# A change to a kernel

A Trainium2 kernel in Tile for eight cores. Each change is traced through the code before it is run; then its result is given, and at the end why.

## The inputs

From the reference program:

~~~python
D_MODEL = 1024
BATCH = 1
SEQ = 2048
DEPTH = 2
HGRN_HEADS = 4
HGRN_KEY = 128
HGRN_VAL = 128
HGRN_KW = HGRN_HEADS * HGRN_KEY
HGRN_VW = HGRN_HEADS * HGRN_VAL
HGRN_CHUNK = 64
POOL_WINDOWS = (2, 4, 8, 16)
POOL_GROUP = 128
POOL_WIDTH = POOL_GROUP * len(POOL_WINDOWS)
FOX_HEADS = 16
FOX_HEAD_DIM = 64
FOX_WIDTH = FOX_HEADS * FOX_HEAD_DIM
FOX_BLOCK = 128
EVEN_IN = 2 * HGRN_KW + 2 * HGRN_VW + 2 * POOL_WIDTH
EVEN_MIX = HGRN_VW + POOL_WIDTH
ODD_IN = 4 * FOX_WIDTH + FOX_HEADS
N_EVEN = (DEPTH + 1) // 2
N_ODD = DEPTH // 2
EPS = 1e-6
kernel_name = 'hybrid_hgrn2_pool_fox_adaln'
_drawn_inputs = setup_float32
def setup_float32(seed: int = 0) -> dict:
    key = jax.random.key(0)
    ks = jax.random.split(key, 16)
    nrm = jax.random.normal
    f32 = jnp.float32
    return {
        'x': nrm(ks[0], (BATCH, SEQ, D_MODEL), f32),
        'c': nrm(ks[1], (BATCH, D_MODEL), f32),
        'norm_g': 1.0 + 0.05 * nrm(ks[2], (DEPTH, D_MODEL), f32),
        'ada_w': 0.5 * D_MODEL ** -0.5 * nrm(ks[3], (DEPTH, D_MODEL, 3 * D_MODEL), f32),
        'ada_b': 0.02 * nrm(ks[4], (DEPTH, 3 * D_MODEL), f32),
        'hgrn_lb': 0.1 * nrm(ks[5], (DEPTH + 1, HGRN_KW), f32),
        'even_w_in': D_MODEL ** -0.5 * nrm(ks[6], (N_EVEN, D_MODEL, EVEN_IN), f32),
        'hgrn_onorm_g': 1.0 + 0.05 * nrm(ks[7], (N_EVEN, HGRN_VW), f32),
        'pool_w': POOL_GROUP ** -0.5 * nrm(ks[8], (N_EVEN, len(POOL_WINDOWS), POOL_GROUP, POOL_GROUP), f32),
        'pool_scale': 1.0 + 0.05 * nrm(ks[9], (N_EVEN, POOL_WIDTH), f32),
        'even_w_out': EVEN_MIX ** -0.5 * nrm(ks[10], (N_EVEN, EVEN_MIX, D_MODEL), f32),
        'odd_w_in': D_MODEL ** -0.5 * nrm(ks[11], (N_ODD, D_MODEL, ODD_IN), f32),
        'fox_b_f': jax.random.uniform(ks[12], (N_ODD, FOX_HEADS), f32, 1.0, 4.0),
        'fox_qnorm_g': 1.0 + 0.05 * nrm(ks[13], (N_ODD, FOX_HEAD_DIM), f32),
        'fox_knorm_g': 1.0 + 0.05 * nrm(ks[14], (N_ODD, FOX_HEAD_DIM), f32),
        'odd_w_out': FOX_WIDTH ** -0.5 * nrm(ks[15], (N_ODD, FOX_WIDTH, D_MODEL), f32),
    }
def setup_float32(seed=0):
    import zlib
    import numpy as np
    out = dict(_drawn_inputs(seed))
    spreads = {}
    factors = {'norm_g': 2.843,
     'ada_b': 3.086,
     'hgrn_lb': 7.319,
     'hgrn_onorm_g': 7.71,
     'pool_scale': 8.0,
     'fox_qnorm_g': 8.0,
     'fox_knorm_g': 8.0}
    for name, (base, spread) in spreads.items():
        noise = np.random.default_rng([zlib.crc32(name.encode()), seed]).standard_normal(out[name].shape)
        drawn = base * np.exp(spread * noise) if base else spread * noise
        out[name] = __import__('jax').numpy.asarray(drawn.astype(out[name].dtype))
    for name, factor in factors.items():
        out[name] = (out[name] * factor).astype(out[name].dtype)
    return out
def setup_inputs():
    return {k: jnp.asarray(v).astype(jnp.bfloat16) for k, v in setup_float32(0).items()}
~~~

## The kernel

This version passes the check below. Parts that the changes do not touch are left out, as marked.

~~~python
import numpy as np
import ml_dtypes
import concourse.bass as bass
from concourse import mybir
from concourse.kernels.custom_comms.mesh import tile_mesh_allgather_device, tile_mesh_alltoall_device
from concourse.libnrt import PhysicalAddress, get_dma_mask_from_physical, logical_to_physical_core_id
F32 = mybir.dt.float32
BF = mybir.dt.bfloat16
FP = mybir.dt.float16
U16 = mybir.dt.uint16
AF = mybir.ActivationFunctionType
ALU = mybir.AluOpType
AX = mybir.AxisListType
EPS = 1e-6
ALL = ("core_a", "core_b", "hbm")
GROUPS = [list(range(8))]
LEVELS = (64, 32, 16)
NIMG = 6
def input_shard_spec():
    return {"ada_w": (None, None, ALL), "ada_b": (None, ALL)}
def _consts():
    p = np.arange(128)[:, None]
    f = np.arange(128)[None, :]
    eye = (p == f).astype(np.float32)
    cols = []
    cols.append(eye.astype(ml_dtypes.bfloat16).view(np.uint16))
    cols.append(eye.astype(np.float16).view(np.uint16))
    cols.append((256.0 * eye).astype(np.float16).view(np.uint16))
    cols.append(np.where(f > p, -1.5e7, 0.0).astype(ml_dtypes.bfloat16).view(np.uint16))
    cols.append(np.where(p > f, -60000.0, 0.0).astype(np.float16).view(np.uint16))
    cols.append(((p // 64) == (f // 64)).astype(ml_dtypes.bfloat16).view(np.uint16))
    m = np.zeros((128, 128), bool)
    for h in LEVELS:
        m |= (p // (2 * h) == f // (2 * h)) & (p % (2 * h) < h) & (f % (2 * h) >= h)
    cols.append(m.astype(np.uint16))
    cols.append(((p // 16 == f // 16) & (p <= f)).astype(np.uint16))
    img = np.ascontiguousarray(np.concatenate(cols, 1))
    tab = np.zeros((8, 128, 80), np.float32)
    for r in range(8):
        tab[r, :, 0:8] = (np.arange(8) < r).astype(np.float32)[None]
        tab[r, :, 8] = float(r > 0)
        q = np.arange(128)
        tab[r, :, 9] = np.where(q < 80, 1.0, -1.0)
        tab[r, :, 10] = np.where(q < 80, 0.0, 1.0)
        for h in range(2):
            tab[r, :, 11 + h] = 16.0 * ((q == 64 + 2 * r + h) | (q == 80 + 2 * r + h))
        for g, w in enumerate((2, 4, 8, 16)):
            t = np.arange(16) + 256 * r
            tab[r, :, 16 + 16 * g:32 + 16 * g] = (w / np.minimum(t + 1, w))[None]
    return img, tab.reshape(1024, 80)
def _root_of(arm):
    base = arm.logical - arm.logical % 8
    phys = [logical_to_physical_core_id(base + r, arm.node_id_4) for r in range(8)]
    masks = [get_dma_mask_from_physical(q, phys[0]) for q in phys]
    rank = arm.logical % 8
    return rank, PhysicalAddress.from_phys(phys[0], node_id=arm.node_id_4), masks[rank], sum(m.bit_count() for m in masks)
def kernel(tc, ins, outs):
    nc = tc.nc
    out = outs[0]
    pe, act, dve, pool_e, sp = nc.tensor, nc.scalar, nc.vector, nc.gpsimd, nc.sync
    img_np, tab_np = _consts()
    img_d = nc.inline_tensor(img_np, name="img")
    tab_d = nc.inline_tensor(tab_np, name="tab")
    def seq(after, before, why):
        tc.add_manual_dep(after.ins, before.ins.name,
                          mybir.DependencyInfo(mybir.DependencyClass.NoSync, mybir.DependencyReason.DATA), reason=why)
    big = []
    def big_dma(dst, src, gate=None, **kw):
        d = sp.dma_start(out=dst, in_=src, **kw)
        sync = mybir.DependencyInfo(mybir.DependencyClass.Sync, mybir.DependencyReason.DATA)
        if len(big) >= 3:
            tc.add_manual_dep(d.ins, big[-3].ins.name, sync, reason="window")
        if gate:
            tc.add_manual_dep(d.ins, gate.pop().ins.name, sync, reason="gate")
        big.append(d)
        return d
    pid = sp.partition_id()
    def lnexp(after):
        t = act.preload_act_table_set("natural_log_exp_and_others")
        if after is not None:
            seq(t, after, "table set")
        return t
    lnexp(None)
    with tc.tile_pool(name="keep", bufs=1) as keep:
        wp_cm = tc.tile_pool(name="wp", bufs=1)
        wp = wp_cm.__enter__()
        def wload(src, n=512, gate=None):
            t = wp.tile([128, 8, n], BF, name="wcol", bufs=8)
            v = src.rearrange("(k p) c -> p k c", p=128)
            for kh in range(2):
                big_dma(t[:, kh * 4:kh * 4 + 4, :], v[:, kh * 4:kh * 4 + 4, :], gate=gate)
            return t
        xa = keep.tile([128, 2, 1024], BF, name="xa")
        xh = keep.tile([16, 1024], BF, name="xh")
        x2 = ins["x"][0]
        ida = keep.tile([128, 256], U16, name="ida")
        img = keep.tile([128, NIMG * 128], U16, name="img_sb")
        tab = keep.tile([128, 80], F32, name="tab_sb")
        prm = keep.tile([64, 128], BF, name="prm")
# ... lines 100 to 102 left out
        def prow(eng, name, ap, n, width=128, off=0):
            nonlocal r0
            eng.dma_start(out=prm[r0:r0 + n, off:off + width], in_=ap)
            rows[name] = r0
            r0 += n
# ... lines 108 to 120 left out
        adw = [wload(ins["ada_w"][0], 384)]
        sp.dma_start(out=xa[:, 0, :], in_=x2[bass.ds(pid * 256, 128), :])
        sp.dma_start(out=xh[:], in_=x2[bass.ds((pid * 256 + 2032) % 2048, 16), :])
        sp.dma_start(out=xa[:, 1, :], in_=x2[bass.ds(pid * 256 + 128, 128), :])
        sp.dma_start(out=tab[:], in_=tab_d[bass.ds(pid * 128, 128), :])
        w0 = {}
        ident_b = ida[:, 0:128].bitcast(BF)
        ident_h = ida[:, 128:256].bitcast(FP)
        id256 = img[:, 0:128].bitcast(FP)
        negu = img[:, 128:256].bitcast(BF)
# ... lines 131 to 134 left out
        ones_b = keep.tile([128, 128], BF, name="ones_b")
        dve.memset(ones_b[:], 1.0)
        eps_t = keep.tile([128, 1], F32, name="eps_t")
        dve.memset(eps_t[:], EPS)
        prf = keep.tile([128, 64], F32, name="prf")
        modg = [keep.tile([128, 8, 3], F32, name=f"modg{l}") for l in range(2)]
        mod = keep.tile([128, 2, 24], F32, name="mod")
        gs = keep.tile([128, 2, 8], F32, name="gs")
        xT = keep.tile([128, 8, 256], BF, name="xT")
        x1T = keep.tile([128, 8, 256], F32, name="x1T")
        h1T = keep.tile([128, 8, 256], FP, name="h1T")
        xsq = keep.tile([128, 8, 256], BF, name="xsq")
        rb = keep.tile([128, 256], F32, name="rb")
        onesf = keep.tile([128, 256], BF, name="onesf")
        dve.memset(onesf[:], 1.0)
        pw = keep.tile([128, 4, 128], BF, name="pw")
        wfl = keep.tile([128, 8, 32], BF, name="wfl")
        cmask = keep.tile([128, 512], BF, name="cmask")
        dve.memset(cmask[:, 0:384], 0.0)
        gbs = keep.tile([128, 1024], F32, name="gbs")
        w1 = {}
        wo0, wo1 = [], []
        def loads0(after):
            gate = [after]
            for name, off in (("q", 0), ("i", 1024), ("u", 2048), ("gb", 2560), ("ga", 1536)):
                w0[name] = wload(ins["even_w_in"][0, :, off:off + 512], gate=gate)
            big_dma(pw[:], ins["pool_w"][0].rearrange("g c d -> c g d"))
        def loads1(after):
            gate = [after]
            for hf in range(2):
                wo0.append(wload(ins["even_w_out"][0, :, hf * 512:hf * 512 + 512], gate=gate))
            for d in range(2):
                big_dma(wfl[:, :, d * 16:d * 16 + 16], ins["odd_w_in"][0, :, 4096:4112].rearrange("(k p) c -> p k c", p=128), gate=gate,
                        allow_slow_non_contiguous=True)
            for name, off in (("k", 1024), ("q", 0), ("v", 2048), ("g", 3072)):
                w1[name] = [wload(ins["odd_w_in"][0, :, off + hf * 512:off + hf * 512 + 512], gate=gate) for hf in range(2)]
            for hf in range(2):
                wo1.append(wload(ins["odd_w_out"][0, :, hf * 512:hf * 512 + 512]))
        with tc.tile_pool(name="l0", bufs=1) as l0:
            hT = [l0.tile([128, 272], FP, name=f"hT{k}") for k in range(8)]
            psA_cm = tc.psum_pool(name="psA", bufs=1)
            psA = psA_cm.__enter__()
            def bank(tag, shape, dt=F32):
                return psA.tile(shape, dt, name="b" + tag, tag=tag, bufs=2 if tag == "C" else 3)
            with tc.tile_pool(name="xnp", bufs=1) as xnp:
                msf = tc.manual_schedule(engines={mybir.EngineType.PE, mybir.EngineType.Activation, mybir.EngineType.DVE})
                msf.__enter__()
                prt = bank("C", [128, 64], BF)
                mps = bank("C", [128, 8])
                tps = [bank("A", [128, 1024], FP) for _ in range(3)]
                ss = xnp.tile([128, 5], F32, name="ss")
# ... lines 186 to 188 left out
                rinv = xnp.tile([128, 4], F32, name="rinv")
                xn = xnp.tile([128, 2, 1024], FP, name="xn")
                xnh = xnp.tile([16, 1024], FP, name="xnh")
                ex = keep.tile([128, 8], F32, name="ex")
                cond = keep.tile([128, 8], FP, name="cond")
                mmine = keep.tile([128, 2, 3], F32, name="mmine")
# ... lines 195 to 203 left out
                def ada(l):
                    for j in range(3):
                        for k in range(8):
                            pe.matmul(mps[:, l * 3 + j:l * 3 + j + 1], adw[l][:, k, j * 128:j * 128 + 128], cond[:, k:k + 1],
                                          start=(k == 0), stop=(k == 7))
                    m = dve.tensor_tensor(mmine[:, l, :], mps[:, l * 3:l * 3 + 3], prf[:, rows["ada_b"] + l * 3:rows["ada_b"] + l * 3 + 3], ALU.add)
                    tile_mesh_allgather_device(tc, modg[l][:], mmine[:, l, :], "R p f -> S p R f", replica_groups=GROUPS)
                    return m
                def modulation(l):
                    m = dve.tensor_copy(out=mod[:, l, :].rearrange("p (r j) -> p r j", j=3), in_=modg[l][:])
                    dve.scalar_tensor_tensor(gs[:, l, :], mod[:, l, 8:16], 1.0, prf[:, rows["norm_g"] + 8 * l:rows["norm_g"] + 8 * l + 8],
                                             ALU.add, ALU.mult)
                    return m
                fv = ins["even_w_in"][0, :, 512:1024].rearrange("(k p) c -> p k c", p=128)
                w0["f"] = wp.tile([128, 8, 512], BF, name="wcol", bufs=8)
# ... lines 219 to 222 left out
                def norm_t(a):
                    dve.tensor_scalar(xn[:, a, :], xa[:, a, :], rinv[:, a:a + 1], None, ALU.mult)
                    for k in range(8):
                        o = (k % 3) * 272
                        pe.transpose(tps[k // 3][:, o + 16 + a * 128:o + 144 + a * 128], xn[:, a, k * 128:k * 128 + 128], ident_h)
                act.activation(sqj, xa[:, 0, :], AF.Square, accum_out=ss[:, 0:1])
                act.activation(rinv[:, 0:1], ss[:, 0:1], AF.Ln, scale=1.0 / 1024, bias=eps_t[:])
# ... lines 230 to 241 left out
                norm_t(1)
                dve.tensor_scalar(xnh[:, 512:1024], xh[:, 512:1024], rinv[0:16, 2:3], None, ALU.mult)
                for k in range(8):
                    o = (k % 3) * 272
                    pe.transpose(tps[k // 3][:, o:o + 16], xnh[:, k * 128:k * 128 + 128], ident_h[0:16, 0:16])
                pe.transpose(prt[:, 32:64], prm[32:64, :], ident_b[32:64, 32:64])
                mod0 = modulation(0)
                loads0(mod0)
                for k in range(8):
                    o = (k % 3) * 272
                    if k in (0, 1, 2, 6, 7):
                        dve.tensor_scalar(hT[k][:], tps[k // 3][:, o:o + 272], gs[:, 0, k:k + 1], mod[:, 0, k:k + 1], ALU.mult, ALU.add)
                    else:
                        act.activation(hT[k][:], tps[k // 3][:, o:o + 272], AF.Identity, bias=mod[:, 0, k:k + 1], scale=gs[:, 0, k:k + 1])
                dve.tensor_copy(out=cmask[:, 384:512], in_=negu)
                dve.tensor_copy(out=prf[:, 32:64], in_=prt[:, 32:64])
                lbp = prf[:, rows["lb"]:rows["lb"] + 12].rearrange("p (l h) -> p l h", h=4)
                lmx = keep.tile([128, 4], F32, name="lmx")
                dve.tensor_tensor(lmx[:], lbp[:, 0, :], lbp[:, 1, :], ALU.max)
                dve.tensor_tensor(lmx[:], lmx[:], lbp[:, 2, :], ALU.max)
                lex = keep.tile([128, 3, 4], F32, name="lex")
                dve.tensor_tensor(lex[:], lbp, lmx[:].unsqueeze(1).to_broadcast([128, 3, 4]), ALU.subtract)
                act.activation(lex[:], lex[:], AF.Exp)
                lsum = keep.tile([128, 4], F32, name="lsum")
# ... lines 266 to 268 left out
                lb = keep.tile([128, 4], F32, name="lb")
                dve.tensor_tensor(lb[:], lex[:, 0, :], lsum[:], ALU.mult)
                omlb = keep.tile([128, 4], F32, name="omlb")
                dve.tensor_scalar(omlb[:], lb[:], -1.0, 1.0, ALU.mult, ALU.add)
                nomlb = keep.tile([128, 4], F32, name="nomlb")
                dve.tensor_scalar(nomlb[:], lb[:], 1.0, -1.0, ALU.mult, ALU.add)
                msf.__exit__(None, None, None)
            sf = l0.tile([128, 4, 256], F32, name="sf")
            sga = l0.tile([128, 4, 256], F32, name="sga")
            sgb = l0.tile([128, 4, 256], F32, name="sgb")
            vv = l0.tile([128, 2, 512], BF, name="vv")
            qq = l0.tile([128, 4, 256], BF, name="qq")
            uu = l0.tile([128, 4, 272], F32, name="uu")
            mixed = l0.tile([128, 8, 256], BF, name="mixed")
            def proj_fm(wt, c2, tag="B"):
                ps = bank(tag, [128, 2, 256])
                for c in range(2):
                    for k in range(8):
                        pe.matmul(ps[:, c, :], wt[:, k, (c2 * 2 + c) * 128:(c2 * 2 + c) * 128 + 128], hT[k][:, 16:272],
                                      start=(k == 0), stop=(k == 7))
                return ps
            def sigmoid(dst, src):
                act.activation(dst, src, AF.Exp, scale=-1.0)
                dve.tensor_scalar(dst, dst, 1.0e18, 1.0, ALU.min, ALU.add)
                act.activation(dst, dst, AF.Ln)
                return act.activation(dst, dst, AF.Exp, scale=-1.0)
            lf = l0.tile([128, 4, 256], F32, name="lf")
            key = l0.tile([128, 4, 256], BF, name="key")
            cum = l0.tile([128, 4, 256], F32, name="cum")
            kd = l0.tile([128, 4, 256], BF, name="kd")
            kdT = l0.tile([128, 8, 128], BF, name="kdT")
            snd = l0.tile([128, 520], BF, name="snd")
            rcv = l0.tile([128, 8, 520], BF, name="rcv")
            SC = l0.tile([128, 8, 128], BF, name="SC")
            XS = l0.tile([128, 4, 128], BF, name="XS")
            xq = l0.tile([128, 4, 256], BF, name="xq")
            xk = l0.tile([128, 4, 256], BF, name="xk")
            qe = l0.tile([128, 4, 256], BF, name="qe")
            W = l0.tile([128, 8, 4], F32, name="W")
            Lm = l0.tile([128, 8, 4], F32, name="Lm")
            Sb = l0.tile([128, 4, 128], BF, name="Sb")
            pl = l0.tile([128, 4, 256], BF, name="pl")
            pool_e.memset(SC[:], 0.0)
            pool_e.memset(W[:], 0.0)
            def flat(t):
                return t[:].rearrange("p h t -> p (h t)")
            def blocks(t, w):
                return flat(t).rearrange("p (b w) -> p b w", w=w)
            def sig_e(dst, src):
                act.activation(dst, src, AF.Exp, scale=-1.0)
            def sig_t(dst):
                dve.tensor_scalar(dst, dst, 1.0e18, 1.0, ALU.min, ALU.add)
            def sig_l(dst):
                act.activation(dst, dst, AF.Ln)
                act.activation(dst, dst, AF.Exp, scale=-1.0)
            def level_diff(eng, hw):
                dl = l0.tile([128, 4, 256], F32, name="dl", bufs=4)
                nb = 1024 // (2 * hw)
                ref = blocks(cum, 2 * hw)[:, :, hw - 1:hw].to_broadcast([128, nb, hw])
                eng.tensor_tensor(blocks(dl, 2 * hw)[:, :, 0:hw], ref, blocks(cum, 2 * hw)[:, :, 0:hw], ALU.subtract)
                eng.tensor_tensor(blocks(dl, 2 * hw)[:, :, hw:], blocks(cum, 2 * hw)[:, :, hw:], ref, ALU.subtract)
                return dl
            def exp_of(src, name, **kw):
                t = l0.tile([128, 4, 256], BF, name=name, tag="ed", bufs=3)
                act.activation(t[:], src, AF.Exp, **kw)
                return t
            def level_x(el, hw):
                xl = l0.tile([128, 4, 256], BF, name="xl", bufs=2)
                dve.tensor_tensor(blocks(xl, 2 * hw)[:, :, 0:hw], blocks(el, 2 * hw)[:, :, 0:hw], blocks(key, 2 * hw)[:, :, 0:hw], ALU.mult)
                dve.tensor_tensor(blocks(xl, 2 * hw)[:, :, hw:], blocks(el, 2 * hw)[:, :, hw:], blocks(qq, 2 * hw)[:, :, hw:], ALU.mult)
                return xl
            def level_mm(lps, xl, hw):
                for b in range(8):
                    o = (b % 2) * 128
                    if hw == 64:
                        xb = xl[:, b // 2, o:o + 128]
                        pe.matmul(lps[b // 4][:, b % 4, :], xb, xb, start=True, stop=True, skip_group_check=True)
                    else:
                        for s in range(0, 128, 2 * hw):
                            pe.matmul(lps[b // 4][s:s + hw, b % 4, s + hw:s + 2 * hw], xl[:, b // 2, o + s:o + s + hw],
                                      xl[:, b // 2, o + s + hw:o + s + 2 * hw], start=True, stop=True, skip_group_check=True,
                                      tile_position=(0, s))
            def mask_in(lps, mask):
                for i2 in range(2):
                    dve.copy_predicated(SC[:, i2 * 4:i2 * 4 + 4, :], mask.unsqueeze(1).to_broadcast([128, 4, 128]), lps[i2][:])
            ups = {}
            def u_mm(c):
                ups[c] = bank("B", [128, 272])
                for k in range(8):
                    pe.matmul(ups[c][:], w0["u"][:, k, c * 128:c * 128 + 128], hT[k][:], start=(k == 0), stop=(k == 7))
            def u_cp(c):
                act.copy(uu[:, c, :], ups[c][:])
# ... lines 361 to 365 left out
            def decay(c2):
                for h in (c2 * 2, c2 * 2 + 1):
                    act.activation(lf[:, h, :], sf[:, h, :], AF.Ln, scale=omlb[:, h:h + 1], bias=lb[:, h:h + 1])
                    dve.tensor_scalar(key[:, h, :], sf[:, h, :], nomlb[:, h:h + 1], omlb[:, h:h + 1], ALU.mult, ALU.add)
                for h in (c2 * 2, c2 * 2 + 1):
                    dve.tensor_tensor_scan(cum[:, h, :], onesf[:], lf[:, h, :], 0.0, ALU.mult, ALU.add)
            def i_proj(a):
                psi = bank("B", [128, 512])
                for k in range(8):
                    pe.matmul(psi[:], hT[k][:, 16 + a * 128:144 + a * 128], w0["i"][:, k, :], start=(k == 0), stop=(k == 7))
                return psi
# ... lines 377 to 394 left out
            ed = l0.tile([128, 4, 256], BF, name="ed", tag="ed", bufs=3)
# ... lines 396 to 423 left out
            db = l0.tile([128, 4, 256], F32, name="dl", bufs=4)
# ... lines 425 to 459 left out
            for gi, w in enumerate((2, 4, 8, 16)):
                nx = l0.tile([128, 4, 272], F32, name="nx", tag="dl", bufs=4)
# ... lines 462 to 465 left out
            def pooled(gi):
                nx, w = nxs[gi], 2 << gi
                dve.tensor_tensor(nx[:, gi, 16:32], nx[:, gi, 16:32], tab[:, 16 + 16 * gi:32 + 16 * gi], ALU.mult)
                dve.scalar_tensor_tensor(pl[:, gi, :], nx[:, gi, 16:], 1.0 / w, uu[:, gi, 16:], ALU.mult, ALU.subtract)
            def gmul(sg, psg, c2, prm_name):
                for c in range(2):
                    h = c2 * 2 + c
                    dve.scalar_tensor_tensor(sg[:, h, :], psg[:, c, :], prf[:, rows[prm_name] + h:rows[prm_name] + h + 1],
                                             sg[:, h, :], ALU.mult, ALU.mult)
# ... lines 475 to 497 left out
            def ga1(c):
                for k in range(8):
                    pe.matmul(psg[1][:, c, :], w0["ga"][:, k, (2 + c) * 128:(2 + c) * 128 + 128], hT[k][:, 16:272],
                              start=(k == 0 and c == 0), stop=(k == 7), skip_group_check=True)
            def enter(h):
                hv = slice(h * 128, h * 128 + 128)
                Wd = l0.tile([128, 7, 128], BF, name="Wd", bufs=4)
                for j in range(7):
                    if h == 2:
                        act.activation(Wd[:, j, :], ident_b, AF.Copy, scale=W[:, j, h:h + 1])
                    else:
                        dve.tensor_scalar(Wd[:, j, :], ident_b, W[:, j, h:h + 1], None, ALU.mult)
                    pe.matmul(Sps[:, h, :], Wd[:, j, :], rcv[:, j, hv], start=(j == 0), stop=(j == 6))
            def pool_out(g2):
                pp = bank("B", [128, 2, 256])
                for c in range(2):
                    pe.matmul(pp[:, c, :], pw[:, g2 * 2 + c, :], pl[:, g2 * 2 + c, :], start=True, stop=True)
                dve.tensor_tensor(mixed[:, 4 + g2 * 2:6 + g2 * 2, :], pp[:], sgb[:, g2 * 2:g2 * 2 + 2, :], ALU.mult)
            orr = l0.tile([128, 4, 256], F32, name="dl", bufs=4)
            def orms(c2):
                o = orr[:, c2 * 2:c2 * 2 + 2, :]
                act.activation(o, npss[c2][:], AF.Ln, scale=1.0 / 128, bias=eps_t[:])
                act.activation(o, o, AF.Exp, scale=-0.5)
            def mix1(c2):
                for c in range(2):
                    h = c2 * 2 + c
                    dve.scalar_tensor_tensor(orr[:, h, :], ops[c2][:, c, :], prf[:, rows["onorm"] + h:rows["onorm"] + h + 1],
                                             orr[:, h, :], ALU.mult, ALU.mult)
            def mix2(c2):
                dve.tensor_tensor(gav[c2], psg[c2][:], gav[c2], ALU.mult)
                dve.tensor_tensor(mixed[:, c2 * 2:c2 * 2 + 2, :], orr[:, c2 * 2:c2 * 2 + 2, :], gav[c2], ALU.mult)
# ... lines 529 to 546 left out
            osq = l0.tile([128, 4, 256], BF, name="osq", tag="ed", bufs=3)
# ... lines 548 to 569 left out
            pso = [bank("B" if i < 3 else "A", [128, 2, 256]) for i in range(4)]
            def out_mm(i, kk, first=False, last=False):
                for j in (2 * i, 2 * i + 1):
                    for n_, k in enumerate(kk):
                        pe.matmul(pso[i][:, j % 2, :], wo0[j // 4][:, k, (j % 4) * 128:(j % 4) * 128 + 128], mixed[:, k, :],
                                  start=(first and n_ == 0 and j % 2 == 0), stop=(last and n_ == len(kk) - 1), skip_group_check=True)
# ... lines 576 to 585 left out
        l1_cm = tc.tile_pool(name="l1", bufs=1, reuse_waits="tile")
        l1 = l1_cm.__enter__()
        x1h = l1.tile([128, 8, 256], FP, name="x1h")
        KS = l1.tile([64, 8, 2, 256], FP, name="KS")
        QS = l1.tile([64, 8, 2, 256], FP, name="QS")
        VS = l1.tile([128, 8, 2, 2, 66], BF, name="VS")
        KK = l1.tile([97, 8, 2, 256], FP, name="KK")
        QQ = l1.tile([97, 8, 2, 256], FP, name="QQ")
        VA = l1.tile([128, 8, 2, 2, 66], BF, name="VA")
        sg1 = l1.tile([128, 8, 256], BF, name="sg1")
        with tc.tile_pool(name="l1t", bufs=1, reuse_waits="tile") as lt:
            ms1 = tc.manual_schedule(engines={mybir.EngineType.PE, mybir.EngineType.Activation, mybir.EngineType.DVE})
            ms1.__enter__()
            onesh = lt.tile([128, 128], FP, name="onesh")
            tot = lt.tile([128, 2], F32, name="tot")
            dve.memset(tot[:], 0.0)
            gcols = {}
            for gname, gscale in (("kg", 1.0), ("qg", 0.125)):
                gcols[gname] = lt.tile([128, 1], F32, name="gcol", bufs=2)
# ... lines 605 to 611 left out
            for j in range(8):
                tmp = lt.tile([128, 256], F32, name="tmp", bufs=8)
# ... lines 614 to 616 left out
                else:
                    tm_i = (pool_e if j in (5, 7) else dve).tensor_tensor(tmp[:], x1T[:, j, :], rb[:], ALU.mult)
                    act.activation(h1T[:, j, :], tmp[:], AF.Identity, scale=gs[:, 1, j:j + 1], bias=mod[:, 1, j:j + 1])
            for i_ in (pool_e.memset(VS[:, :, :, :, 64:66], 1.0), pool_e.memset(onesh[:], 1.0), pool_e.tensor_copy(out=x1h[:], in_=x1T[:]),
                       pool_e.memset(KK[96:97, :, :, :], -16.0)):
                seq(i_, tm_i, "norm first")
            P = slice(64, 96)
            dg = lt.tile([128, 8, 128], FP, name="dg")
            for j in range(8):
                dve.tensor_scalar(dg[:, j, :], ident_h, mod[:, 1, 16 + j:17 + j], None, ALU.mult)
            for h in range(2):
                dve.tensor_scalar(QQ[P, :, h, :], onesf[P, :].unsqueeze(1).to_broadcast([32, 8, 256]), tab[P, 11 + h:12 + h], None, ALU.mult)
            bf_c = prf[P, rows["bf"]:rows["bf"] + 1]
            fo = {n_: lt.tile([128, 256], F32, name=n_) for n_ in ("az", "mz", "cf", "ncf")}
            nhi = lt.tile([128, 256], FP, name="nhi")
            nsd = lt.tile([128, 256], FP, name="nsd")
            totg = lt.tile([128, 8, 2], F32, name="totg")
            tm = lt.tile([128, 8], F32, name="tm")
            offs = lt.tile([128, 1], F32, name="offs")
            def forget1():
# ... lines 637 to 646 left out
                dve.tensor_copy(out=tot[P, 0:1], in_=cf[P, 255:256])
                tile_mesh_allgather_device(tc, totg[:], tot[:], "R p f -> S p R f", replica_groups=GROUPS)
            def forget2():
                cf, ncf = fo["cf"], fo["ncf"]
                dve.tensor_tensor(tm[P, :], totg[P, :, 0], tab[P, 0:8], ALU.mult)
                dve.tensor_reduce(offs[P, :], tm[P, :], AX.X, ALU.add)
                dve.tensor_scalar(ncf[P, :], cf[P, :], offs[P, :], -1.0 / 16, ALU.add, ALU.mult)
                dve.tensor_copy(out=nhi[P, :], in_=ncf[P, :])
                dve.tensor_scalar(ncf[P, :], ncf[P, :], tab[P, 10:11], None, ALU.mult)
                dve.scalar_tensor_tensor(nsd[P, :], nhi[P, :], tab[P, 9:10], ncf[P, :], ALU.mult, ALU.add)
                for h in range(2):
                    tile_mesh_allgather_device(tc, KK[P, :, h, :], nsd[P, :], "R p f -> S p R f", replica_groups=GROUPS)
            sqs = {}
            def proj_c(ps, wt, c2, c):
                for k in range(8):
                    pe.matmul(ps[:, c, :], wt[c2 // 2][:, k, (c2 % 2 * 2 + c) * 128:(c2 % 2 * 2 + c) * 128 + 128], h1T[:, k, :],
                              start=(k == 0), stop=(k == 7))
            def sq_of(n, ps):
                sq = lt.tile([128, 2, 256], BF, name="sq", bufs=2)
                act.activation(sq[:], ps[:], AF.Square)
                sqs[n] = (ps, sq)
            def finish(n):
                ps, sq = sqs.pop(n)
                dst, gcol = (KS, gcols["kg"]) if n < 4 else (QS, gcols["qg"])
                c2 = n % 4
                ns = bank("A", [128, 2, 256])
                pe.matmul(ns[:], blk1, sq[:], start=True, stop=True)
                ri = lt.tile([128, 2, 256], F32, name="ri", bufs=2)
                act.activation(ri[:], ns[:], AF.Ln, scale=1.0 / 64, bias=eps_t[:])
                act.activation(ri[:], ri[:], AF.Exp, scale=-0.5)
                for hh in range(2):
                    s = slice(hh * 64, hh * 64 + 64)
                    dve.scalar_tensor_tensor(dst[0:64, c2 * 2:c2 * 2 + 2, hh, :], ps[s], gcol[s], ri[s], ALU.mult, ALU.mult)
                if n == 3:
                    tile_mesh_alltoall_device(tc, KK[0:64].rearrange("p c h t -> p c (h t)"), KS[:].rearrange("p c h t -> p c (h t)"), replica_groups=GROUPS)
                if n == 7:
                    tile_mesh_alltoall_device(tc, QQ[0:64].rearrange("p c h t -> p c (h t)"), QS[:].rearrange("p c h t -> p c (h t)"), replica_groups=GROUPS)
            ps01 = [bank("B", [128, 2, 256]) for _ in range(2)]
            for k in range(8):
                for c2 in range(2):
                    for c in range(2):
                        pe.matmul(ps01[c2][:, c, :], w1["k"][0][:, k, (c2 * 2 + c) * 128:(c2 * 2 + c) * 128 + 128], h1T[:, k, :],
                                  start=(k == 0 and c == 0), stop=(k == 7), skip_group_check=True)
            sq_of(0, ps01[0])
            sq_of(1, ps01[1])
            for n in range(2, 8):
                ps = bank("C" if n == 3 else "B", [128, 2, 256])
                wt = w1["k" if n < 4 else "q"]
                if n == 2:
                    proj_c(ps, wt, n % 4, 0)
                    finish(0)
                    finish(1)
                else:
                    proj_c(ps, wt, n % 4, 0)
                    if n > 3:
                        finish(n - 1)
                    else:
                        finish(2)
                if n == 4:
# ... lines 706 to 710 left out
            for a in range(2):
                for hf in range(2):
                    ps = bank("B", [128, 512])
                    for k in range(8):
                        pe.matmul(ps[:], h1T[:, k, a * 128:a * 128 + 128], w1["v"][hf][:, k, :],
                                  start=(k == 0), stop=(k == 7))
                        if a == 0 and hf == 0 and k == 3:
                            finish(7)
                    act.copy(VS[:, hf * 4:hf * 4 + 4, a, :, 0:64], ps[:].rearrange("p (c h d) -> p c h d", d=64, h=2))
                    if a == 0:
                        gb = bank("C", [128, 512])
                        for j in range(4):
                            pe.matmul(gb[:, j * 128:j * 128 + 128], onesh[:], dg[:, hf * 4 + j, :], start=True, stop=True)
                        act.copy(gbs[:, hf * 512:hf * 512 + 512], gb[:])
            tile_mesh_alltoall_device(tc, VA[:].rearrange("p c a h d -> p c (a h d)"), VS[:].rearrange("p c a h d -> p c (a h d)"), replica_groups=GROUPS)
            ms1.__exit__(None, None, None)
        with tc.tile_pool(name="att", bufs=1, reuse_waits="tile") as at:
            OT = [at.tile([128, 8, 128], BF, name=f"OT{p}") for p in range(2)]
            OR = [at.tile([128, 8, 128], BF, name=f"OR{p}") for p in range(2)]
            def ktok(h, lo, n, np_):
                if n <= 256 - lo % 256:
                    return KK[0:np_, lo // 256, h, lo % 256:lo % 256 + n]
                return KK[0:np_, lo // 256:(lo + n) // 256, h, :]
            wg = [t[:].bitcast(FP) for t in wo1]
            sgs = [(0, 0), (0, 1), (0, 2), (0, 3), (1, 3), (1, 2), (1, 1), (1, 0)]
            NS = len(sgs)
            mxs, mhs, Os, PTs, Ons = {}, {}, {}, {}, {}
            def p1_chunks(n):
                p, s_ = sgs[n]
                return [(n, b, c, h, min(512, (4 * s_ + p + 2 * b + 1) * 128 - c * 512))
                        for b in range(2) for c in range((4 * s_ + p + 2 * b) // 4 + 1) for h in range(2)]
            def emit_p1(n, b, c, h, w):
                p, s_ = sgs[n]
                i0 = 4 * s_ + p
                if n not in mxs:
                    mxs[n] = at.tile([128, 2, 2, 4], F32, name="mx", bufs=3)
# ... lines 747 to 750 left out
                S = bank("A", [128, 512])
                q_l = QQ[0:96, i // 2, h, p * 128:p * 128 + 128]
                parts = [(0, 256), (256, 128)] if w == 384 else [(0, w)]
                for si, (a0, wd) in enumerate(parts):
                    pe.matmul(S[:, a0:a0 + wd], q_l, ktok(h, c * 512 + a0, wd, 96), start=(si == 0), stop=True, skip_group_check=True)
                if c == i // 4:
                    sj = at.tile([128, 512], BF, name="sj", bufs=2)
                    dve.tensor_tensor_reduce(out=sj[:, 0:w], in0=S[:, 0:w], in1=cmask[:, 512 - w:512], scale=1.0,
                                             scalar=-1.0e30, op0=ALU.add, op1=ALU.max, accum_out=mx[:, b, h, c:c + 1])
                else:
                    dve.tensor_reduce(mx[:, b, h, c:c + 1], S[:, 0:w], AX.X, ALU.max)
            def emit_m(n):
                p, s_ = sgs[n]
                mc = at.tile([128, 2, 2], F32, name="mc", bufs=2)
                dve.tensor_reduce(mc[:], mxs[n][:, :, :, 0:(4 * s_ + p + 2) // 4 + 1], AX.X, ALU.max)
                mhs[n] = at.tile([128, 2, 2], FP, name="mh", bufs=3)
                dve.tensor_scalar(mhs[n][:], mc[:], 1.0 / 16, None, ALU.mult)
            def emit_R(n):
                p, s_ = sgs[n]
                R = bank("B", [128, 2, 2, 128])
                for h in range(2):
                    for b in range(2):
                        pe.matmul(R[96:97, h, b, :], mhs[n][:, b, h:h + 1], ident_h, start=(h == 0 and b == 0), stop=True, tile_position=(0, 96),
                                  skip_group_check=True)
                act.copy(QQ[96:97, 2 * s_:2 * s_ + 2, :, p * 128:p * 128 + 128].rearrange("o r h t -> o h r t"), R[96:97])
            def emit_ST(n, j):
                p, s_ = sgs[n]
                i0 = 4 * s_ + p
                ST = bank("B", [128, 512])
                PT = at.tile([128, 512], BF, name="PT", bufs=6)
                lst = []
                if j <= i0:
                    for h in range(2):
                        pe.matmul(ST[:, h * 256:h * 256 + 256], ktok(h, j * 128, 128, 97), QQ[0:97, 2 * s_:2 * s_ + 2, h, p * 128:p * 128 + 128],
                                  start=(h == 0), stop=True, skip_group_check=True)
                        if j == i0:
                            pe.matmul(ST[:, h * 256:h * 256 + 128], id256, negl, start=False, stop=True, skip_group_check=True)
                        for b in range(2):
                            lst.append((j, b, h, slice(h * 256 + b * 128, h * 256 + b * 128 + 128)))
                else:
                    for jj in range(2):
                        for h in range(2):
                            o = (jj * 2 + h) * 128
                            pe.matmul(ST[:, o:o + 128], ktok(h, (j + jj) * 128, 128, 97), QQ[0:97, 2 * s_ + 1, h, p * 128:p * 128 + 128],
                                      start=(jj == 0 and h == 0), stop=True, skip_group_check=True)
                            if jj == 1:
                                pe.matmul(ST[:, o:o + 128], id256, negl, start=False, stop=True, skip_group_check=True)
                            lst.append((j + jj, 1, h, slice(o, o + 128)))
                e = act.activation(PT[:], ST[:], AF.Exp)
                if n == 1 and j == 0:
                    for hf in range(2):
                        for k in range(8):
                            g = pool_e.tensor_tensor(wg[hf][:, k, :], wo1[hf][:, k, :], gbs[:, hf * 512:hf * 512 + 512], ALU.mult)
                            tc.add_manual_dep(g.ins, e.ins.name, mybir.DependencyInfo(mybir.DependencyClass.Sync, mybir.DependencyReason.DATA),
                                              reason="after the exchanges")
                PTs[n, j] = (PT, lst)
            def emit_PV(n, j):
                if n not in Os:
                    Os[n] = bank("C", [128, 2, 2, 65])
                PT, lst = PTs[n, j]
                for (jk, b, h, sl) in lst:
                    pe.matmul(Os[n][:, b, h, :], PT[:, sl], VA[:, jk // 2, jk % 2, h, 0:65], start=(jk == 0 and b == 0 and h == 0),
                              stop=True, skip_group_check=True)
            def emit_N(n):
                O = Os[n]
                rec = at.tile([128, 2, 2, 1], F32, name="rec", bufs=2)
                dve.reciprocal(rec[:], O[:, :, :, 64:65])
                Ons[n] = at.tile([128, 2, 2, 64], BF, name="On", bufs=2)
                dve.tensor_tensor(Ons[n][:], O[:, :, :, 0:64], rec[:].to_broadcast([128, 2, 2, 64]), ALU.mult)
            def emit_T(n):
                p, s_ = sgs[n]
                T = bank("B", [128, 2, 128], BF)
                for b in range(2):
                    pe.transpose(T[:, b, :], Ons[n][:, b, :, :].rearrange("p h d -> p (h d)"), ident_b)
                act.copy(OT[p][:, 2 * s_:2 * s_ + 2, :], T[:])
            def tail_send(p):
                tile_mesh_alltoall_device(tc, OR[p][:], OT[p][:], replica_groups=GROUPS)
            ogs, fins = {}, []
            def tail_og(p):
                ogs[p] = at.tile([128, 8, 128], BF, name="og", bufs=2)
                dve.tensor_tensor(ogs[p][:], OR[p][:], sg1[:, :, p * 128:p * 128 + 128], ALU.mult)
            def tail_Y(p, hf):
                Y = bank("B", [128, 512])
                for j in range(4):
                    pe.matmul(Y[:, j * 128:j * 128 + 128], x1h[:, hf * 4 + j, p * 128:p * 128 + 128], ident_h,
                              start=(j == 0), stop=False, skip_group_check=True)
                for k in range(8):
                    pe.matmul(Y[:], ogs[p][:, k, :], wg[hf][:, k, :], start=False, stop=(k == 7), skip_group_check=True)
                fin = at.tile([128, 512], BF, name="fin", bufs=4)
                act.copy(fin[:], Y[:])
                if (p, hf) != (0, 0):
                    fins.append((p, hf, fin))
                    return
                full = wp.tile([128, 8, 512], BF, name="full", tag="wcol", bufs=8)
                tile_mesh_allgather_device(tc, full[:], fin[:], "R p f -> S p R f", replica_groups=GROUPS)
                sp.dma_start(out=out[0].rearrange("(r a p) f -> a p r f", p=128, a=2)[p, :, :, hf * 512:hf * 512 + 512], in_=full[:])
            def emit_G(c2):
                ps = bank("B", [128, 2, 256])
                for c in range(2):
                    for k in range(8):
                        pe.matmul(ps[:, c, :], w1["g"][c2 // 2][:, k, (c2 % 2 * 2 + c) * 128:(c2 % 2 * 2 + c) * 128 + 128], h1T[:, k, :],
                                  start=(k == 0), stop=(k == 7))
                graw = at.tile([128, 2, 256], FP, name="graw", bufs=2)
                act.copy(graw[:], ps[:])
                sgt = at.tile([128, 2, 256], F32, name="sgt", bufs=2)
                return [(0, lambda: act.activation(sgt[:], graw[:], AF.Exp, scale=-1.0)),
                        (1, lambda: dve.tensor_scalar(sgt[:], sgt[:], 1.0e18, 1.0, ALU.min, ALU.add)),
                        (0, lambda: act.activation(sgt[:], sgt[:], AF.Ln)),
                        (0, lambda: act.activation(sgt[:], sgt[:], AF.Exp, scale=-1.0)),
                        (1, lambda: dve.tensor_tensor(sg1[:, c2 * 2:c2 * 2 + 2, :], graw[:], sgt[:], ALU.mult))]
            LAT = 0.2
            t_pe = t_dve = t_act = 0.0
            s_free = [0.0] * 3
            st_free = [0.0] * 3
            chunks = [ch for n in range(NS) for ch in p1_chunks(n)]
            left1 = [len(p1_chunks(n)) for n in range(NS)]
            sts = [(n, j) for n in range(NS) for j in range(4 * sgs[n][1] + sgs[n][0] + 2)]
            left2 = [4 * s_ + p + 2 for p, s_ in sgs]
            m_done, r_done, on_done, exp_done = {}, {}, {}, {}
            pvs, todo_R, todo_T, todo_Y = [], [], [], []
            todo_G = [0, 1, 2, 3]
            later = []
            ms = tc.manual_schedule(engines={mybir.EngineType.PE, mybir.EngineType.Activation, mybir.EngineType.DVE})
            ms.__enter__()
            while chunks or sts or pvs or todo_R or todo_T or todo_Y or todo_G or later:
                later.sort(key=lambda e: e[0])
                while later and (later[0][0] <= max(t_pe, min(t_act, t_dve)) or not (chunks or sts or pvs or todo_R or todo_T or todo_Y or todo_G)):
                    t0, eng, fn, nxt = later.pop(0)
                    if eng == 0:
                        t_act = max(t_act, t0) + 0.5
                        done = t_act
                    else:
                        t_dve = max(t_dve, t0) + 0.5
                        done = t_dve
# ... lines 885 to 907 left out
                def st_slot(cost):
                    global_t = max(t_act, t_pe + LAT) + cost
                    st_free[st_free.index(min(st_free))] = global_t + LAT
                    return global_t
                if kind == "T":
                    n = todo_T.pop(0)
# ... lines 914 to 940 left out
                    if left1[n] == 0:
                        emit_m(n)
                        t_dve += 0.35
                        m_done[n] = t_dve
                        todo_R.append(n)
                elif kind == "G":
                    stages = emit_G(todo_G.pop(0))
                    t_pe = start + 2.1
                    t_act = st_slot(0.48)
                    later.append((t_act, stages[0][0], stages[0][1], stages[1:]))
                elif kind == "PV":
                    n, j = pvs.pop(0)
                    emit_PV(n, j)
                    t_pe = start + 0.14
                    left2[n] -= 1
                    if left2[n] == 0:
                        t_dve = max(t_dve, t_pe + LAT) + 0.6
                        on_done[n] = t_dve
                        emit_N(n)
                        todo_T.append(n)
                else:
                    _, hf = todo_Y.pop(0)
                    if hf == 0:
                        tail_og(0)
                        t_dve = t_dve + 0.6
                        start = max(start, t_dve + LAT)
                    tail_Y(0, hf)
                    t_pe = start + 2.4
                    t_act = st_slot(0.48)
            ms.__exit__(None, None, None)
            tail_send(1)
            tail_Y(0, 1)
            tail_og(1)
            for hf in range(2):
                tail_Y(1, hf)
            fulls = [w1["q"][0], w1["q"][1], w1["k"][0]]
            with tc.collective(replica_groups=GROUPS, shared_outs=[f[:] for f in fulls], sems=3) as cc:
                for arm in tc.SwitchCoreId([mybir.EngineType.Pool]):
                    rank, root, mask, total = _root_of(arm)
                    for e in range(3):
                        cc.remote_dma(fulls[e][:, rank, :], fins[e][2][:], remote_sem=cc.sems[e], pid=root.pnc, routing_id=root.rid,
                                      dma_engine_mask=mask)
                    if rank == 0:
                        for e in range(3):
                            cc.wait_inc(cc.sems[e], total, acquire=[fulls[e][:]])
                for e, (p, hf, _) in enumerate(fins):
                    sp.dma_start(out=out[0].rearrange("(r a p) f -> a p r f", p=128, a=2)[p, :, :, hf * 512:hf * 512 + 512], in_=fulls[e][:])
        psA_cm.__exit__(None, None, None)
        l1_cm.__exit__(None, None, None)
        wp_cm.__exit__(None, None, None)
~~~

## The check

Each version is built for the chip and then run in the instruction-level simulator with its race detector on. The run must end, and the outputs must be finite and agree with the reference within bounds. A version can fail by a data race, a semaphore race, a deadlock, NaN or inf, wrong values, a read of memory that it has not written, or a refusal by the build. The simulator fills memory that was never written with NaN and refuses most reads of bytes that still belong to an earlier tile. Tile gives a tile its slot at its first write; tiles of one tag take their slots in the order in which the code first writes them, while other ready work may be reordered; a deadlock over slots is found when the kernel is built. The race detector takes semaphore waits and drains, with what follows from them, as order. Queue order serves between TensorE's matmuls and transposes, except in the row-tile case below; on another engine it does not order a compute instruction's write after an earlier compute instruction's read, whatever the distance. It also counts as data races, when nothing orders them, two engines on one PSUM bank and 32-partition quadrant, reads included; two matmuls from different row tiles of one tiling mode into one bank and quadrant; and two Pool instructions in which different Q7 cores both read or both write the same 16 partitions, the cores being counted from each operand's start partition. A wait on an engine's compute instruction covers its earlier compute instructions. Most reads of SBUF or PSUM bytes last written under another tensor's name are refused, padding included.

## Change 1, to the kernel above

~~~diff
--- before.py
+++ after.py
@@ -53,7 +53,7 @@
     phys = [logical_to_physical_core_id(base + r, arm.node_id_4) for r in range(8)]
     masks = [get_dma_mask_from_physical(q, phys[0]) for q in phys]
     rank = arm.logical % 8
-    return rank, PhysicalAddress.from_phys(phys[0], node_id=arm.node_id_4), masks[rank], sum(m.bit_count() for m in masks)
+    return rank, PhysicalAddress.from_phys(phys[0], node_id=arm.node_id_4), masks[rank], sum(m.bit_count() for m in masks[1:])
 def kernel(tc, ins, outs):
     nc = tc.nc
     out = outs[0]
@@ -836,14 +836,21 @@
                               start=(j == 0), stop=False, skip_group_check=True)
                 for k in range(8):
                     pe.matmul(Y[:], ogs[p][:, k, :], wg[hf][:, k, :], start=False, stop=(k == 7), skip_group_check=True)
-                fin = at.tile([128, 512], BF, name="fin", bufs=4)
+                fin = at.tile([128, 512], BF, name="fin", bufs=1)
                 act.copy(fin[:], Y[:])
-                if (p, hf) != (0, 0):
-                    fins.append((p, hf, fin))
-                    return
                 full = wp.tile([128, 8, 512], BF, name="full", tag="wcol", bufs=8)
                 tile_mesh_allgather_device(tc, full[:], fin[:], "R p f -> S p R f", replica_groups=GROUPS)
                 sp.dma_start(out=out[0].rearrange("(r a p) f -> a p r f", p=128, a=2)[p, :, :, hf * 512:hf * 512 + 512], in_=full[:])
+            def tail_q(p, q):
+                Y = bank("B", [128, 256])
+                for j in range(2):
+                    pe.matmul(Y[:, j * 128:j * 128 + 128], x1h[:, q * 2 + j, p * 128:p * 128 + 128], ident_h,
+                              start=(j == 0), stop=False, skip_group_check=True)
+                for k in range(8):
+                    pe.matmul(Y[:], ogs[p][:, k, :], wg[q // 2][:, k, q % 2 * 256:q % 2 * 256 + 256], start=False, stop=(k == 7), skip_group_check=True)
+                fin = at.tile([128, 256], BF, name="finq", bufs=6)
+                act.copy(fin[:], Y[:])
+                fins.append((out[0].rearrange("(r a p) f -> a p r f", p=128, a=2)[p, :, :, q * 256:q * 256 + 256], fin))
             def emit_G(c2):
                 ps = bank("B", [128, 2, 256])
                 for c in range(2):
@@ -968,23 +975,32 @@
                     t_pe = start + 2.4
                     t_act = st_slot(0.48)
             ms.__exit__(None, None, None)
+            mst = tc.manual_schedule(engines={mybir.EngineType.PE, mybir.EngineType.Activation, mybir.EngineType.DVE})
+            mst.__enter__()
             tail_send(1)
-            tail_Y(0, 1)
+            tail_q(0, 2)
+            tail_q(0, 3)
             tail_og(1)
-            for hf in range(2):
-                tail_Y(1, hf)
-            fulls = [w1["q"][0], w1["q"][1], w1["k"][0]]
-            with tc.collective(replica_groups=GROUPS, shared_outs=[f[:] for f in fulls], sems=3) as cc:
-                for arm in tc.SwitchCoreId([mybir.EngineType.Pool]):
+            for q in range(4):
+                tail_q(1, q)
+            mst.__exit__(None, None, None)
+            fulls = [w1[n_][hf] for n_ in "qkv" for hf in range(2)]
+            with tc.collective(replica_groups=GROUPS, shared_outs=[f[:] for f in fulls], sems=6) as cc:
+                for arm in tc.SwitchCoreId([mybir.EngineType.Pool, mybir.EngineType.SP]):
                     rank, root, mask, total = _root_of(arm)
-                    for e in range(3):
-                        cc.remote_dma(fulls[e][:, rank, :], fins[e][2][:], remote_sem=cc.sems[e], pid=root.pnc, routing_id=root.rid,
-                                      dma_engine_mask=mask)
-                    if rank == 0:
-                        for e in range(3):
-                            cc.wait_inc(cc.sems[e], total, acquire=[fulls[e][:]])
-                for e, (p, hf, _) in enumerate(fins):
-                    sp.dma_start(out=out[0].rearrange("(r a p) f -> a p r f", p=128, a=2)[p, :, :, hf * 512:hf * 512 + 512], in_=fulls[e][:])
+                    if rank:
+                        for e, (_, fin) in enumerate(fins):
+                            cc.remote_dma(fulls[e][:, rank, 0:256], fin[:], remote_sem=cc.sems[e], pid=root.pnc, routing_id=root.rid,
+                                          dma_engine_mask=mask)
+                        continue
+                    for e in range(6):
+                        cc.wait_inc(cc.sems[e], total, acquire=[fulls[e][:, 1:8, 0:256]])
+                    for own, e in ((1, 0), (1, 1), (1, 2), (1, 3), (0, 0), (0, 1), (1, 4), (1, 5), (0, 2), (0, 3), (0, 4), (0, 5)):
+                        dst, fin = fins[e]
+                        if own:
+                            sp.dma_start(out=dst[:, 0, :], in_=fin[:])
+                        else:
+                            sp.dma_start(out=dst[:, 1:8, :], in_=fulls[e][:, 1:8, 0:256])
         psA_cm.__exit__(None, None, None)
         l1_cm.__exit__(None, None, None)
         wp_cm.__exit__(None, None, None)
~~~

### Trace

1. The diff, hunk by hunk.
 - `_root_of`: the fourth value becomes the bit count over `masks[1:]`, ranks 1 to 7 only.
 - `tail_Y`: tag `fin` goes from 4 slots to 1. The `fins.append` branch is removed, so every call gathers into a `wcol` tile `full` and stores it.
 - `tail_q` (new): bank tag B `[128,256]` fp32, x1h blocks `2q` and `2q+1`, a 256-column half of `wg[q // 2]`, and tag `finq` with 6 slots.
 - Tail: a manual schedule on PE, Activation and DVE; six `tail_q` calls replace three `tail_Y` calls.
 - Final collective: six `wcol` tiles (q, k, v) instead of three, 6 semaphores, arms on Pool and SP. Rank 0 no longer sends, and only rank 0 stores.

2. Is `tail_Y` still called for anything but (0, 0)? The loop calls `tail_Y(0, hf)` for entries of `todo_Y`, and the lines that fill it are left out. In the old code each non-(0,0) call appended to `fins`, and `fulls` had three entries, indexed by `enumerate(fins)`. The three calls after the loop already supplied those entries, so a loop entry with hf=1 would have indexed `fulls[3]`. The loop therefore makes only the (0,0) call. One `fin` slot serves one tile.

3. `tail_q` arithmetic. q=0: j=0,1 read x1h blocks 0,1 and `wg[0][:, k, 0:256]`. q=2: blocks 4,5 and `wg[1][:, k, 0:256]`. q=3: blocks 6,7 and `wg[1][:, k, 256:512]`. The output columns `q*256` agree. Y is 1 KiB in one 2 KiB bank. The first matmul has start and clears the whole bank's bits. The j=1 matmul finds columns 128:256 clear and overwrites. The eight 256-column matmuls then add over both halves; the Trainium skill's PSUM page states this rule for matmuls without `first_mm`. No other group opens in that tile.

4. Tags and bytes. `fin` falls from 4 x 1 KiB to 1 KiB, and `finq` adds 6 x 512 B. The sum per partition is unchanged at 4 KiB. Six `finq` tiles in six slots never reuse one.

5. `fins` order: (0,2), (0,3), (1,0), (1,1), (1,2), (1,3), e = 0..5. Destinations are `[128, 8, 256]` views. `dst[:, 0, :]` takes fin `[128,256]`, and `dst[:, 1:8, :]` takes `fulls[e][:, 1:8, 0:256]`; both shapes match. With the (0,0) gather, which stores p=0 columns 0:512, they cover p=0 columns 512:1024 and p=1 columns 0:1024 with no overlap.

6. Semaphore values. Rank r in 1..7 sends once per e with mask `masks[r]`. Rank 0 sends nothing, and `total` drops its mask. The old total counted all eight because all eight sent. Each e has its own semaphore and one wait, so no other transfer's increments can fill its count.

7. Are the stored bytes written first on rank 0? Row 0 of `fulls[e]` is not read: it comes from fin by the `own` store. Rows 1:8, columns 0:256 are acquired by `cc.wait_inc(..., acquire=[fulls[e][:, 1:8, 0:256]])`, exactly the region the SP store reads. The tiles are the w1 tiles under their own names, so no other name owns these bytes. The fin reads on SP and by the remote DMA depend on `act.copy(fin[:], Y[:])` through tracked tile accesses.

8. Is SP ordered behind a wait issued in the arm? The arms now name Pool and SP, and the stores sit in the rank-0 arm after the acquire. The printed lines do not show which engine executes `wait_inc`; the acquire on the region gives Tile the edge to the SP readers either way.

9. Other ranks now leave parts of `out` unwritten. In the old code those ranks stored `fulls`, whose rows only root received, so their stores held weight bytes. A checked copy on those ranks would already have been wrong, so root's output must be the one compared.

10. Slots of `wcol`, 8 in all. First generation: adw 2 (the second load is left out) plus w0 f, q, i, u, gb, ga = 8. Then wo0 2, k 2, q 2, v 2, g 2, wo1 2, full 1. A tile's release follows all its accessors, and q, k, v are now accessed by the last collective. All six are therefore held to the end. g0, g1 can take the wo0 slots after layer 0. That makes eight.

11. Where does wo1 go? Formerly k1, v0, v1 came free early; now only g0, g1 can come free. They are released after the four `emit_G` calls on PE. `emit_G` reads h1T and w1 g, not wo1. The first reader of wo1 is the Pool multiply, and PE first needs wg in `tail_Y(0,0)`. `tail_og(0)` precedes that and reads all of sg1, which the four G stages write. The G matmuls thus come before Y on PE, and the wo1 loads can land in time.

12. Where does `full` go? At its first write the held tiles are q, k, v (6) and wo1 (2): 8 of 8. wo1[0] is last read by `tail_q(1,1)` and wo1[1] by `tail_q(1,3)`. So the (0,0) gather must run after `tail_q(1,1)`, which needs `ogs[1]`, then `OR[1]`, then `tail_send(1)`. That exchange is written after the gather. If collectives kept code order, this would be a cycle.

13. Is that order kept? `full` is the last `wcol` tile, so nothing in its tag queues behind it. Tile lets other ready work pass, and the PE/Activation/DVE manual schedules do not list Pool. `tail_send(1)` touches OT[1] and OR[1], unrelated to `full`, `fin` or `wcol`. No `tail_q` reads `full`, and `fin` has no second user. The gather can be scheduled late, into wo1[0]'s slot. The schedule is one for all cores, so the order agrees among peers. The inside of the mesh helper is not printed; a hidden edge between collectives there would turn this into a deadlock.

14. The final collective needs fins 0..5 from ACT, none of which depend on the gather. Whichever of the two goes first, neither waits on the other for data.

15. Weighing. No certain fault follows from the printed lines. Shapes, counts, PSUM flags and acquired regions agree. The riskiest new access is the first write of `full` in a tag with all eight slots held. What closes it is the release of wo1[0] after `tail_q(1,1)`, with `tail_send(1)` free to pass on Pool. The forecast is a pass, with a slot deadlock at the build as the main alternative.

Verdict before the run: it passes the check (chance of passing: 60 in 100).

### Result

The version deadlocked.

~~~text
concourse.bass_interp.DeadlockException: Deadlock detected!
Tile full_2354 (needed by I-2356, InstRemoteDMABroadcastHostgenTriggerAnt from custom_comms/mesh.py::135) is waiting for a slot of tag 'wcol' of pool 'wp' (bufs=8); all of that tag's slots are held by wcol_748, wcol_751, wcol_754, wcol_757, wcol_760, wcol_763, wcol_772, wcol_775.
If the tiles on a line above must be live at the same time, raise bufs= for their tag or give some of them another tag.
Core 0, ins I-2359, InstRemoteDMABroadcastHostgenTriggerAnt from custom_comms/mesh.py::144 deadlocked waiting for instruction I-2356, InstRemoteDMABroadcastHostgenTriggerAnt from custom_comms/mesh.py::135 to complete in instruction I-2359
Core 0, ins I-2360, InstRemoteWaitInc from custom_comms/mesh.py::156 deadlocked waiting for instruction I-2359, InstRemoteDMABroadcastHostgenTriggerAnt from custom_comms/mesh.py::144 to complete in instruction I-2360
Core 0, ins I-2360, InstRemoteWaitInc from custom_comms/mesh.py::156 deadlocked waiting for instruction I-2356, InstRemoteDMABroadcastHostgenTriggerAnt from custom_comms/mesh.py::135 to start in instruction I-2360
Core 0, ins I-2361, InstDMACopy from kernel.py::843 deadlocked waiting for instruction I-2360, InstRemoteWaitInc from custom_comms/mesh.py::156 to complete in instruction I-2361
Core 0, ins I-2712, InstRemoteDMABroadcastHostgenTriggerAnt from custom_comms/mesh.py::135 deadlocked waiting for instruction I-2360, InstRemoteWaitInc from custom_comms/mesh.py::156 to start in instruction I-2712
Core 0, ins I-2713, InstRegisterAlu from custom_comms/mesh.py::135 deadlocked waiting for instruction I-2359, InstRemoteDMABroadcastHostgenTriggerAnt from custom_comms/mesh.py::144 to start in instruction I-2713
Core 0, ins I-2715, InstRemoteDMABroadcastHostgenTriggerAnt from custom_comms/mesh.py::144 deadlocked waiting for instruction I-2712, InstRemoteDMABroadcastHostgenTriggerAnt from custom_comms/mesh.py::135 to complete in instruction I-2715
[cut]
~~~

## Trying a fix

Step 12 holds: `full_2354` finds eight `wcol` holders, likely q, k, v and wo1, and I-2712, likely `tail_send(1)`, waits for the gather's I-2360 to start. The message is cut. Landing six 256-column quarters in three tiles, two each, leaves `full` a slot.

~~~diff
--- before.py
+++ after.py
@@ -985,6 +985,7 @@
                 tail_q(1, q)
             mst.__exit__(None, None, None)
-            fulls = [w1[n_][hf] for n_ in "qkv" for hf in range(2)]
-            with tc.collective(replica_groups=GROUPS, shared_outs=[f[:] for f in fulls], sems=6) as cc:
+            land = [w1["q"][0], w1["q"][1], w1["k"][0]]
+            fulls = [f[:].rearrange("p k c -> p (k c)")[:, o:o + 2048].rearrange("p (k c) -> p k c", c=256) for f in land for o in (0, 2048)]
+            with tc.collective(replica_groups=GROUPS, shared_outs=[f[:] for f in land], sems=6) as cc:
                 for arm in tc.SwitchCoreId([mybir.EngineType.Pool, mybir.EngineType.SP]):
                     rank, root, mask, total = _root_of(arm)
~~~

Three tiles of 4096 elements per partition hold six disjoint runs of 2048, so k1, v0 and v1 come free again and `full` gets a slot before the tail. Semaphores, totals and acquired rows stay as they are, and no space is added. The new risk is two semaphores guarding halves of one tile. The rank-0 arm with stores on SP has also not run yet and may hide a second fault. A pass is more likely. Chance of passing: 77 in 100.

The patched version was refused by the build.

~~~text
ValueError: After the barrier signal I-2798 (kernel.py:989), a core can reach the end of the program without waiting for the barrier (by arm 4 of any switch_core_id). On that path, issue one of the tc.collective's transfers or signals, or call its wait_entry_barrier.
~~~

### A second try, on top of the first

The slot deadlock is not in this message: the build now stops at a rule about the entry barrier of a collective, which may be a second fault that the first hid. After the signal I-2798 at line 989, likely the final `tc.collective`, a path reaches the end without waiting for the barrier. Ranks 1 to 7 issue six `cc.remote_dma` each; rank 0 issues none since `if rank:` encloses them, and `cc.wait_inc` only declares a count. Arm 4 is likely rank 0's arm, under another numbering. The repair gives that arm a transfer. The sends leave the `if`, so `total` must count all of `masks` again and each acquire must cover row 0, which rank 0 now writes; its own stores from `fin` stay.

~~~diff
--- before.py
+++ after.py
@@ -54,5 +54,5 @@
     masks = [get_dma_mask_from_physical(q, phys[0]) for q in phys]
     rank = arm.logical % 8
-    return rank, PhysicalAddress.from_phys(phys[0], node_id=arm.node_id_4), masks[rank], sum(m.bit_count() for m in masks[1:])
+    return rank, PhysicalAddress.from_phys(phys[0], node_id=arm.node_id_4), masks[rank], sum(m.bit_count() for m in masks)
 def kernel(tc, ins, outs):
     nc = tc.nc
@@ -990,11 +990,11 @@
                 for arm in tc.SwitchCoreId([mybir.EngineType.Pool, mybir.EngineType.SP]):
                     rank, root, mask, total = _root_of(arm)
+                    for e, (_, fin) in enumerate(fins):
+                        cc.remote_dma(fulls[e][:, rank, 0:256], fin[:], remote_sem=cc.sems[e], pid=root.pnc, routing_id=root.rid,
+                                      dma_engine_mask=mask)
                     if rank:
-                        for e, (_, fin) in enumerate(fins):
-                            cc.remote_dma(fulls[e][:, rank, 0:256], fin[:], remote_sem=cc.sems[e], pid=root.pnc, routing_id=root.rid,
-                                          dma_engine_mask=mask)
                         continue
                     for e in range(6):
-                        cc.wait_inc(cc.sems[e], total, acquire=[fulls[e][:, 1:8, 0:256]])
+                        cc.wait_inc(cc.sems[e], total, acquire=[fulls[e]])
                     for own, e in ((1, 0), (1, 1), (1, 2), (1, 3), (0, 0), (0, 1), (1, 4), (1, 5), (0, 2), (0, 3), (0, 4), (0, 5)):
                         dst, fin = fins[e]
~~~

Every arm now issues six transfers, so each path waits for the barrier, as in the passing kernel. Eight senders match a total over eight masks on each of six semaphores, and the acquired run covers all eight rows. The own-row stores read `fin`, which other transfers only read too. Remaining risks are the SP stores inside an arm and the slots of `wcol`, whose check may not have been reached. A pass is more likely. Chance of passing: 76 in 100.

The patched version passed the check.

The pass confirms both causes, though the patched version was not run on a chip. The landing halves end the slot cycle, and the sends from rank 0 meet the barrier rule, so the patch cures the fault for the check. It gives up the change's saving of rank 0's transfers and its smaller count. The message asked for one transfer or signal on that path, or a call of `wait_entry_barrier`, so less than six sends might do. No printed line reads row 0 of the landing halves, so the second try's claim that each acquire must cover it is not shown; the wider acquire was not tested alone.

## Why change 1 failed

Two rules decide the case.

The first comes from the first message: the later mesh exchange may not start before the earlier gather's wait has started. The gather cannot start without a slot, so its tile may not rely on one that comes free behind that exchange. Before the change `fulls` kept only q0, q1 and k0, so three other projection tiles had left the tag before the tail, and `full` had a slot.

The second comes from the build's refusal in the tries: once a core has signalled the entry barrier of a collective, its path by each arm of a `switch_core_id` must wait for that barrier before the end of the program, through a transfer, a signal or the explicit wait. A declared count is none of these. Before the change the sends stood outside any condition on the rank, so the arm of rank 0 met the rule as well. The slot deadlock was reported first and hid this fault.

On a chip. The build stops while the instructions are being ordered, so no program exists and nothing reaches a chip.

The trace in hindsight. Steps 10 to 12 formed the right count, 8 of 8, and named the cycle. Step 13 dismissed it: "Tile lets other ready work pass, and the PE/Activation/DVE manual schedules do not list Pool." A schedule that leaves Pool unlisted does not show that two collectives may change places; that was assumed. The printed order was enough to raise the alarm: the gather is issued inside the loop, `tail_send(1)` after it, and every slot it could get depends on that later exchange.

Step 14 falls with it. Fins 2 to 5 need `ogs[1]`, so with the exchange held behind the gather they do depend on the gather. Step 15 rests on step 13 where it has `tail_send(1)` "free to pass on Pool", and is false there too.

Step 6 noted that "Rank 0 sends nothing" and checked only the counts. The sums agree, but the arm was left with nothing that waits for the entry barrier, and the build refused that once the slots were cured. The patched version lets rank 0 send again and counts all eight masks.

Step 8 left open which engine executes `wait_inc`. By default none does: it declares a count, and later accesses to the `acquire` region wait for it, so the SP stores of rows 1:8 are ordered.

Step 11 overstates one read: `tail_og(0)` takes only 128 of the 256 tokens of each sg1 block, not all of sg1. Each G stage writes whole blocks, so its order of G before Y still holds.

To carry over. When a change keeps more tiles of a full tag live to the end, check whether the next tile of that tag can get a slot without any work behind a later mesh collective. In this build a later exchange waited for the earlier gather's wait to start. When a change takes the sends out of one arm of a collective, check as well that this arm still waits for the entry barrier.
